# A change to a kernel

A Trainium2 kernel in Tile. Each change is traced through the code before it is run; then its result is given, and at the end why.

## The reference

~~~python
import numpy as np
def setup_inputs():
    batch, m, k, n = 16, 512, 1024, 768
    return {
        "x": np.random.randn(batch, m, k).astype(np.float32),
        "weight": np.random.randn(k, n).astype(np.float32),
        "sub_value": np.random.randn(batch, m, n).astype(np.float32),
    }
def reference(x: np.ndarray, weight: np.ndarray, sub_value: np.ndarray) -> np.ndarray:
    return (np.matmul(x, weight) - sub_value).astype(np.float32)
import numpy as _np_drawn
_drawn = setup_inputs
def setup_inputs():
    _np_drawn.random.seed(147538502)
    return _drawn()
~~~

## The kernel

This version passes the check below.

~~~python
from contextlib import ExitStack
import concourse.bass as bass
import concourse.tile as tile
from concourse import bass_utils, mybir
from concourse._compat import with_exitstack
from concourse.ordered_engine_set import OrderedEngineSet
P = 128
Q = 32
F32 = mybir.dt.float32
F16 = mybir.dt.float16
SEGMENTS = [(0, 1), (1, 7)] + [(at, 8) for at in range(8, 64, 8)]
NX, NSO = 16, 32
N16, NXT, NPT, NPO = 4, 4, 2, 3
N16P, NXTP = 2, 1
TA = 2
CA = 2
LEAD_DVE = 7
LEAD_TURN = 5
EARLY = 4
PER = 6
HEAD = 3
ON_DVE = frozenset(range(10, 60, 6))
HEAD_SLOT = None
LOOP = (4, 6, 10)
TRANSFERS = [
    ('x', 0, 1), ('w', 0, 1), ('x', 1, 1), ('w', 1, 1), ('x', 2, 1), ('w', 2, 1),
    ('x', 3, 2), ('w', 3, 1), ('s', 0, 1), ('x', 5, 3), ('s', 1, 3), ('x', 8, 4),
    ('s', 4, 4), ('x', 12, 4), ('s', 8, 8), ('x', 16, 2), ('x', 18, 6), ('s', 16, 8),
    ('x', 24, 8), ('o', 0, 1), ('o', 1, 7), ('s', 24, 8), ('x', 32, 8), ('s', 32, 8), ('x', 40, 8),
    ('o', 8, 8), ('o', 16, 8), ('s', 40, 8), ('x', 48, 8), ('s', 48, 8), ('x', 56, 8),
    ('o', 24, 8), ('o', 32, 8), ('s', 56, 8), ('o', 40, 8), ('o', 48, 8), ('o', 56, 5),
    ('o', 61, 2), ('o', 63, 1),
]
class Queue:
    def __init__(self, nc, engine):
        self.nc, self.engine, self.ops, self.seen = nc, engine, [], {}
    def add(self, make, waits=(), then=None, always=False):
        need = []
        for sem, value in waits:
            if value > 0 and (always or self.seen.get(sem.name, 0) < value):
                self.seen[sem.name] = value
                need.append((sem, value))
        self.ops.append((make, need, then))
    def emit(self, ops, value=lambda sem, v: v, after=lambda sem: None):
        for make, need, then in ops:
            for sem, v in need[:-1]:
                self.engine.wait_ge(sem, value(sem, v))
                after(sem)
            ins = make()
            if need:
                sem, v = need[-1]
                ins.wait_op(sem, value(sem, v), "sem-ge")
                after(sem)
            if then:
                ins.then_inc(*then)
    def emit_loop(self, bodies):
        first, second = bodies[0], bodies[1]
        sems, firsts, steps = {}, {}, {}
        for one in bodies:
            assert [[s.name for s, _ in n] for _, n, _ in one] == [[s.name for s, _ in n] for _, n, _ in first]
        for make, need, then in first:
            for sem, v in need:
                sems[sem.name] = sem
                firsts.setdefault(sem.name, []).append(v)
        later = {}
        for make, need, then in second:
            for sem, v in need:
                later.setdefault(sem.name, []).append(v)
        grow = {s: later[s][0] - firsts[s][0] for s in firsts}
        for n, one in enumerate(bodies):
            at = {s: iter(v) for s, v in firsts.items()}
            for _, need, _ in one:
                for sem, v in need:
                    assert v == next(at[sem.name]) + n * grow[sem.name]
        for s, v in firsts.items():
            steps[s] = [b - a for a, b in zip(v, v[1:] + [v[0] + grow[s]])]
        regs = {s: self.engine.alloc_register(f"at_{s}") for s in sems}
        for s, r in regs.items():
            self.engine.reg_mov(r, firsts[s][0])
        left = {s: iter(v) for s, v in steps.items()}
        def after(sem):
            step = next(left[sem.name])
            if step:
                self.engine.reg_add(regs[sem.name], regs[sem.name], step)
        with self.nc.Fori(0, len(bodies), engines=OrderedEngineSet([self.engine.engine]), head_slot=HEAD_SLOT):
            self.emit(first, value=lambda sem, v: regs[sem.name], after=after)
@with_exitstack
def kernel_body(
    ctx: ExitStack,
    tc: tile.TileContext,
    x: bass.AP,
    weight: bass.AP,
    sub_value: bass.AP,
    out: bass.AP,
):
    nc = tc.nc
    x_flat = x.flatten_outer_dims()
    sub_flat = sub_value.flatten_outer_dims()
    out_flat = out.flatten_outer_dims()
    M_TOT, K = x_flat.shape
    _, N = weight.shape
    n_mt = M_TOT // P
    NS = N // 2
    KW = K // 2
    n_c = KW // P
    def view(flat, at, n):
        first, size = next(one for one in SEGMENTS if one[0] <= at < sum(one))
        assert at + n <= first + size
        rows = flat[first * P : (first + size) * P].rearrange("(p j) c -> p j c", p=P, j=size)
        return rows[:, at - first : at - first + n]
    w_c = weight.rearrange("(c p r) n -> c p r n", p=P, r=2)
    section = ctx.enter_context(ExitStack())
    section.enter_context(tc.tile_critical(no_gpsimd_drain=True))
    def sbuf(name, shape, dtype):
        return ctx.enter_context(nc.sbuf_tensor(name, shape, dtype)).ap()
    def psum(name, shape, dtype):
        return ctx.enter_context(nc.psum_tensor(name, shape, dtype)).ap()
    ident = sbuf("ident", [P, P], F32)
    ones = sbuf("ones", [P, Q], F32)
    along = sbuf("along", [P, Q], F32)
    across = sbuf("across", [P, Q], F32)
    w_sb = sbuf("w_sb", [P, n_c, 2, N], F16)
    x_ring = sbuf("x_ring", [P, NX, K], F32)
    so_ring = sbuf("so_ring", [P, NSO, N], F32)
    x16_b = sbuf("x16_b", [P, N16, K], F16)
    xt_b = sbuf("xt_b", [P, NXT, K], F16)
    x16p_b = sbuf("x16p_b", [P, N16P, 2, K], F16)
    xtp_b = sbuf("xtp_b", [P, NXTP, 2, K], F16)
    idle_w = sbuf("idle_w", [P, P], F16)
    stub = sbuf("stub", [P, 2], F16)
    mark = sbuf("mark", [P, 1], F32)
    idle_x = sbuf("idle_x", [P, 512], F16)
    pt_b = psum("pt_b", [P, NPT, K], F16)
    po_b = psum("po_b", [P, NPO, 2, 512], F32)
    counter = {}
    for name in ("ident", "idle", "w", "cast", "evac", "pair", "turn", "mul", "finish"):
        counter[name] = tc.alloc_semaphore(name)
    so_far = dict.fromkeys(counter, 0)
    def count(name):
        so_far[name] += 1
        return (counter[name], 1)
    sp, pe = Queue(nc, nc.sync), Queue(nc, nc.tensor)
    act, dve, pool = Queue(nc, nc.scalar), Queue(nc, nc.vector), Queue(nc, nc.gpsimd)
    pool.add(lambda: nc.gpsimd.memset(idle_w, 0.0), then=count("idle"))
    pool.add(lambda: nc.gpsimd.memset(idle_x, 0.0), then=count("idle"))
    dve.add(lambda: nc.vector.memset(ones, 1.0), then=count("ident"))
    dve.add(lambda: nc.vector.memset(ident, 0.0), then=count("ident"))
    dve.add(lambda: nc.vector.tensor_tensor_scan(
        out=along, data0=ones, data1=ones, initial=0.0, op0=mybir.AluOpType.mult, op1=mybir.AluOpType.add,
    ), waits=[(counter["ident"], 1)], then=count("ident"))
    dve.add(lambda: nc.vector.transpose(across, along), waits=[(counter["ident"], 3)], then=count("ident"))
    for a in range(P // Q):
        here = slice(a * Q, (a + 1) * Q)
        dve.add(lambda here=here: nc.vector.tensor_tensor(
            out=ident[here, here], in0=along[here], in1=across[here], op=mybir.AluOpType.is_equal,
        ), waits=[(counter["ident"], 4)], then=count("ident"))
    made = so_far["ident"]
    ready = (counter["pair"], counter["evac"])
    def loaded_matmul(out, weights, moving, start, stop):
        with nc.discard():
            full = nc.tensor.matmul(out, weights, moving, start=start, stop=stop).ins
        return nc.tensor.add_instruction(mybir.InstMatmult(
            name=nc.get_next_instruction_name(), engine=full.engine, ins=list(full.ins), outs=list(full.outs),
            start_tensor_calc=full.start_tensor_calc, stop_tensor_calc=full.stop_tensor_calc,
            tile_size=full.tile_size, tile_position=full.tile_position, ldweights=False,
        ))
    landed = {}
    cast_at, evac_at, pair_at, turn_at, mul_at, finish_at, w_at = {}, {}, {}, {}, {}, {}, {}
    slot = {}
    used = dict.fromkeys(("x16", "xt", "x16p", "xtp", "pt", "po"), 0)
    holder = {}
    def take(pool_name, n, mi):
        b = used[pool_name] % n
        used[pool_name] += 1
        slot[pool_name, mi] = b
        before = holder.get((pool_name, b))
        holder[pool_name, b] = mi
        return b, before
    todo = list(TRANSFERS)
    done = {"w": set(), "x": set(), "s": set(), "o": set(), "cast": set(), "finish": set()}
    staged = {}
    lanes = []
    of_x, of_s, of_o = {}, {}, {}
    known = set()
    def lane(tag):
        for one in lanes:
            if one["tags"] <= known:
                break
        else:
            one = {"sem": tc.alloc_semaphore(f"lane{len(lanes)}"), "value": 0, "tags": set()}
            lanes.append(one)
        one["value"] += 16
        one["tags"].add(tag)
        return one["sem"], one["value"]
    def issue():
        nonlocal known
        while todo:
            kind, at, n = todo[0]
            span = set(range(at, at + n))
            old = {t - NX if kind == "x" else t - NSO for t in span}
            need, by = {
                "w": (set(), "o"),
                "x": ({t for t in old if t >= 0}, "cast"),
                "s": ({t for t in old if t >= 0}, "o"),
                "o": (span, "finish"),
            }[kind]
            if not need <= done[by]:
                return
            todo.pop(0)
            done[kind] |= span
            if kind == "w":
                first = NSO - 2 * (n_c - at)
                st = so_ring[:, first : first + 2]
                sem, value = lane((kind, at))
                sp.add(lambda st=st, at=at: nc.sync.dma_start(out=st, in_=w_c[at]), then=(sem, 16))
                for r in range(2):
                    dve.add(
                        lambda at=at, r=r, st=st: nc.vector.tensor_copy(out=w_sb[:, at, r], in_=st[:, r]),
                        waits=[(sem, value)], then=count("w"),
                    )
                    staged[first + r] = so_far["w"]
                w_at[at] = so_far["w"]
                continue
            ring, size, flat = {
                "x": (x_ring, NX, x_flat), "s": (so_ring, NSO, sub_flat), "o": (so_ring, NSO, out_flat)
            }[kind]
            here = ring[:, at % size : at % size + n]
            there = view(flat, at, n)
            waits = []
            if kind == "x" and need:
                waits.append((counter["cast"], max(cast_at[t] for t in need)))
                last = max(need, key=lambda t: cast_at[t])
                known |= {tag for t, tag in of_x.items() if t in cast_at and cast_at[t] <= cast_at[last]}
            if kind == "s":
                for t in need:
                    waits.append(landed["o", t])
                    known.add(of_o[t])
                for t in span:
                    if t % NSO in staged:
                        waits.append((counter["w"], staged.pop(t % NSO)))
                        known |= {("w", c) for c in w_at if w_at[c] <= waits[-1][1]}
            if kind == "o":
                waits.append((counter["finish"], max(finish_at[t] for t in need)))
                known |= {of_s[t] for t in finish_at if finish_at[t] <= max(finish_at[u] for u in need)}
            sem, value = lane((kind, at))
            for t in span:
                landed[kind, t] = (sem, value)
                {"x": of_x, "s": of_s, "o": of_o}[kind][t] = (kind, at)
            if kind == "o":
                here, there = there, here
            sp.add(lambda here=here, there=there: nc.sync.dma_start(out=here, in_=there), waits, (sem, 16))
    def cast(mi):
        assert mi in done["x"]
        done["cast"].add(mi)
        x_in = x_ring[:, mi % NX]
        first = mi - mi % 2
        waits = [landed["x", mi]]
        if first in ON_DVE:
            if mi == first:
                b, before = take("x16p", N16P, mi)
                if before is not None:
                    waits.append((counter["pair"], pair_at[before]))
            to = x16p_b[:, slot["x16p", first], mi - first]
        else:
            b, before = take("x16", N16, mi)
            if before is not None:
                waits.append((counter["turn"], turn_at[before]))
            to = x16_b[:, b]
        act.add(lambda: nc.scalar.copy(out=to, in_=x_in), waits, count("cast"))
        cast_at[mi] = so_far["cast"]
        issue()
    def transposes(mi):
        def one(c):
            def f():
                waits = []
                if c == 0:
                    b, before = take("pt", NPT, mi)
                    waits.append((counter["cast"], cast_at[mi]))
                    if before is not None:
                        waits.append((counter["evac"], evac_at[before]))
                b = slot["pt", mi]
                words = pt_b[:, b].bitcast(F32)[:, c * P : (c + 1) * P]
                from_ = x16_b[:, slot["x16", mi]].bitcast(F32)[:, c * P : (c + 1) * P]
                last = c == n_c - 1
                pe.add(lambda: nc.tensor.transpose(words, from_, ident), waits, count("turn") if last else None)
                if last:
                    turn_at[mi] = so_far["turn"]
                    waits = [(counter["turn"], turn_at[mi])]
                    if mi - mi % 2 == EARLY:
                        if mi == EARLY:
                            take("xtp", NXTP, mi)
                        to = xtp_b[:, slot["xtp", EARLY], mi - EARLY]
                    else:
                        d, before = take("xt", NXT, mi)
                        if before is not None:
                            waits.append((counter["mul"], mul_at[before]))
                        to = xt_b[:, d]
                    act.add(lambda: nc.scalar.copy(out=to, in_=pt_b[:, b]), waits, count("evac"))
                    evac_at[mi] = so_far["evac"]
            return f
        return [one(c) for c in range(n_c)]
    def transposes_dve(mi):
        x16 = x16p_b[:, slot["x16p", mi]].bitcast(F32).rearrange("p j (c q) -> p (j c) q", c=n_c)
        blocks = [(a, b) for a in range(P // Q) for b in range(P // Q)]
        def one(n, a, b):
            def f():
                waits = []
                if n == 0:
                    d, before = take("xtp", NXTP, mi)
                    waits.append((counter["cast"], cast_at[mi + 1]))
                    if before is not None:
                        waits.append((counter["mul"], mul_at[before + 1]))
                xt = xtp_b[:, slot["xtp", mi]].bitcast(F32).rearrange("p j (c m) -> p (j c) m", c=n_c)
                last = n == len(blocks) - 1
                dve.add(lambda: nc.vector.transpose(
                    xt[b * Q : (b + 1) * Q, :, a * Q : (a + 1) * Q],
                    x16[a * Q : (a + 1) * Q, :, b * Q : (b + 1) * Q],
                ), waits, count("pair") if last else None)
                if last:
                    pair_at[mi] = so_far["pair"]
            return f
        return [one(n, a, b) for n, (a, b) in enumerate(blocks)]
    def matmuls(mi, c):
        first = mi - mi % 2
        on_dve = first in ON_DVE or first == EARLY
        waits = []
        if c == 0:
            b, before = take("po", NPO, mi)
            if on_dve:
                waits.append((counter["pair"], pair_at[first]))
            if not on_dve:
                waits.append((counter["evac"], evac_at[mi]))
            elif mi == first:
                waits.append((counter["evac"], evac_at[mi + 1 if mi == EARLY else mi - 1]))
            if before is not None:
                waits.append((counter["finish"], finish_at[before]))
        if mi < HEAD:
            waits.append((counter["w"], w_at[c]))
        xt = xtp_b[:, slot["xtp", first], mi - first] if on_dve else xt_b[:, slot["xt", mi]]
        po = po_b[:, slot["po", mi]]
        for r in range(2):
            weights = xt[:, 2 * P * c + r : 2 * P * (c + 1) : 2]
            pe.add(lambda weights=weights: nc.tensor.ldweights(weights, tile_position=(0, 0)), [w for w in waits if w[0] in ready])
            waits = [w for w in waits if w[0] not in ready]
            for h in range(2):
                last = c == n_c - 1 and r == 1 and h == 1
                pe.add(lambda r=r, h=h, weights=weights: loaded_matmul(
                    po[:, h, :NS],
                    weights,
                    w_sb[:, c, r, h * NS : (h + 1) * NS],
                    start=(c == 0 and r == 0),
                    stop=(c == n_c - 1 and r == 1),
                ), waits, count("mul") if last else None)
                waits = []
        if c == n_c - 1:
            mul_at[mi] = so_far["mul"]
    def finish(mi):
        assert mi in done["s"]
        done["finish"].add(mi)
        o = so_ring[:, mi % NSO].rearrange("p (h n) -> p h n", h=2)
        po = po_b[:, slot["po", mi]]
        dve.add(lambda: nc.vector.tensor_tensor(
            out=o, in0=po[:, :, :NS], in1=o, op=mybir.AluOpType.subtract
        ), [landed["s", mi], (counter["mul"], mul_at[mi])], count("finish"))
        finish_at[mi] = so_far["finish"]
        issue()
    issue()
    def idle(n):
        pe.add(lambda: nc.tensor.ldweights(idle_w, tile_position=(0, 0)), [(counter["idle"], 2)])
        for _ in range(n):
            pe.add(lambda: loaded_matmul(po_b[:, NPO - 1, 0], idle_w, idle_x, start=True, stop=True))
    def lead(mi):
        return LEAD_DVE if mi - mi % 2 in ON_DVE else TA + CA
    def transpose_tile(mi):
        for f in transposes(mi):
            f()
    idle(13)
    cast(0)
    pe.add(lambda: loaded_matmul(po_b[:, NPO - 1, 0], idle_w, idle_x, start=True, stop=True), [(counter["ident"], made)])
    transpose_tile(0)
    idle(5)
    matmuls(0, 0)
    cast(1)
    transpose_tile(1)
    idle(4)
    matmuls(0, 1)
    matmuls(1, 0)
    matmuls(1, 1)
    cast(2)
    transpose_tile(2)
    idle(3)
    matmuls(0, 2)
    matmuls(1, 2)
    for c in range(3):
        matmuls(2, c)
    cast(3)
    transpose_tile(3)
    for mi in range(HEAD):
        matmuls(mi, 3)
        finish(mi)
    cast(HEAD + 1)
    transpose_tile(HEAD + 1)
    ahead = HEAD + TA
    if EARLY is not None:
        cast(HEAD + 2)
        tr = transposes(HEAD + 2)
        for c in range(n_c):
            matmuls(HEAD, c)
            for f in tr[2 * c : 2 * c + 2] if c < 2 else []:
                f()
        finish(HEAD)
        ahead += 1
    if EARLY is not None:
        pool.add(lambda: nc.gpsimd.memset(mark, 0.0), [(counter["evac"], evac_at[EARLY + 1])], count("pair"))
        pair_at[EARLY] = so_far["pair"]
    for mi in range(ahead, n_mt):
        if mi - lead(mi) <= HEAD:
            cast(mi)
    waiting = []
    marks = {}
    for mi in range(HEAD + (EARLY is not None), n_mt):
        marks[mi] = len(pe.ops)
        if LOOP and mi >= LOOP[0] and (mi - LOOP[0]) % LOOP[1] == 0 and mi <= LOOP[0] + LOOP[1] * LOOP[2]:
            pe.seen.clear()
        t = mi + TA
        tr = transposes(t) if ahead <= t < n_mt and t - t % 2 not in ON_DVE else []
        for c in range(n_c):
            matmuls(mi, c)
            if tr:
                tr[c]()
        for t in range(max(mi, ahead), n_mt + 2 * (EARLY is not None)):
            if t - (lead(t) if t < n_mt else LEAD_DVE) == mi:
                cast(t) if t < n_mt else act.add(
                    lambda t=t: nc.scalar.copy(out=stub[:, t - n_mt : t - n_mt + 1], in_=ident[:, :1]), [(counter["ident"], made)], count("cast")
                )
        finish(mi)
        if mi + LEAD_TURN in ON_DVE:
            waiting += transposes_dve(mi + LEAD_TURN)
        for f in waiting[:PER]:
            f()
        del waiting[:PER]
    assert not todo
    marks[n_mt] = len(pe.ops)
    for q in (sp, pool, act, dve):
        q.emit(q.ops)
    first, size, times = LOOP
    pe.emit(pe.ops[: marks[first]])
    ends = [marks[first + size * n] for n in range(times + 1)]
    pe.emit_loop([pe.ops[a:b] for a, b in zip(ends, ends[1:])])
    pe.emit(pe.ops[ends[-1] :])
    left = [one for one in lanes if not one["tags"] <= known]
    last = next(one for one in left if of_o[n_mt - 1] in one["tags"])
    for one in left:
        if one is not last:
            nc.sync.wait_ge(one["sem"], one["value"])
    section.close()
    with tc.tile_critical(sync_engine=mybir.EngineType.SP, no_gpsimd_drain=True):
        nc.sync.wait_ge(last["sem"], last["value"])
_INS = ['x', 'weight', 'sub_value']
_OUTS = [((16, 512, 768), 'float32')]
def kernel(**inputs):
    import numpy as _np
    import concourse.bacc as _bacc
    import concourse.tile as _tile
    from concourse import mybir as _mybir
    from concourse.bass_utils import run_bass_kernel_spmd as _run
    nc = _bacc.Bacc("TRN2", target_bir_lowering=False, num_devices=1)
    arrays, args = {}, []
    for name in _INS:
        a = _np.ascontiguousarray(inputs[name])
        if a.dtype.kind in "iu":
            a = a.astype(_np.int64)
        arrays[f"in_{name}_dram"] = a
        args.append(nc.dram_tensor(f"in_{name}_dram", a.shape, _mybir.dt.from_np(a.dtype), kind="ExternalInput").ap())
    for i, (shape, dtype) in enumerate(_OUTS):
        dt = _mybir.dt.from_np(_np.dtype(dtype))
        args.append(nc.dram_tensor(f"out_{i}_dram", shape, dt, kind="ExternalOutput").ap())
    with _tile.TileContext(nc) as tc:
        kernel_body(tc, *args)
    r = _run(nc, [arrays], core_ids=[0])
    got = tuple(r.results[0][f"out_{i}_dram"] for i in range(len(_OUTS)))
    return got[0]
~~~

## The check

Each version is built for the chip and then run in the instruction-level simulator with its race detector on. The run must end, and the outputs must be finite and agree with the reference within bounds. A version can fail by a data race, a semaphore race, a deadlock, NaN or inf, wrong values, a read of memory that it has not written, or a refusal by the build. The simulator fills memory that was never written with NaN and refuses most reads of bytes that still belong to an earlier tile. Tile gives a tile its slot at its first write; tiles of one tag take their slots in the order in which the code first writes them, while other ready work may be reordered; a deadlock over slots is found when the kernel is built. The race detector takes semaphore waits and drains, with what follows from them, as order. Queue order serves between TensorE's matmuls and transposes, except in the row-tile case below; on another engine it does not order a compute instruction's write after an earlier compute instruction's read, whatever the distance. It also counts as data races, when nothing orders them, two engines on one PSUM bank and 32-partition quadrant, reads included; two matmuls from different row tiles of one tiling mode into one bank and quadrant; and two Pool instructions in which different Q7 cores both read or both write the same 16 partitions, the cores being counted from each operand's start partition. A wait on an engine's compute instruction covers its earlier compute instructions. Most reads of SBUF or PSUM bytes last written under another tensor's name are refused, padding included.

## Change 1, to the kernel above

~~~diff
--- before.py
+++ after.py
@@ -19,6 +19,7 @@
 EARLY = 4
 PER = 6
 HEAD = 3
+PARTS = (15, 14, 12, 8, 4, 75)
 ON_DVE = frozenset(range(10, 60, 6))
 HEAD_SLOT = None
 LOOP = (4, 6, 10)
@@ -248,7 +249,18 @@
                 {"x": of_x, "s": of_s, "o": of_o}[kind][t] = (kind, at)
             if kind == "o":
                 here, there = there, here
-            sp.add(lambda here=here, there=there: nc.sync.dma_start(out=here, in_=there), waits, (sem, 16))
+            if (kind, at) != ("o", 0):
+                sp.add(lambda here=here, there=there: nc.sync.dma_start(out=here, in_=there), waits, (sem, 16))
+                continue
+            cut, low = N - 16, 0
+            sp.add(lambda: nc.sync.dma_start(out=here[:, :, :cut], in_=there[:, :, :cut]), waits, (sem, 16))
+            for part in PARTS:
+                one, high = lane((kind, at)), low + part
+                sp.add(lambda low=low, high=high: nc.sync.dma_start(
+                    out=here[low:high, :, cut:], in_=there[low:high, :, cut:]
+                ), then=(one[0], 16))
+                low = high
+            assert low == P
     def cast(mi):
         assert mi in done["x"]
         done["cast"].add(mi)
~~~

### Trace

**Step 1. The diff in order.**
- Hunk 1 adds `PARTS = (15, 14, 12, 8, 4, 75)`, used only in `issue`.
- Hunk 2 leaves every transfer but `('o', 0)` on the old `sp.add`. For `('o', 0)` it queues one DMA over columns `:cut` with the old waits, then six DMAs over columns `cut:` in partition bands. Each band takes its own `lane` and has no waits. It touches the store of tile 0, `so_ring`, lane semaphores, and the names `here`, `there`, `cut`, `low`.

**Step 2. Sizes.** 15+14+12+8+4+75 = 128, so `assert low == P` holds. `cut` = 768 - 16 = 752. The segment of tile 0 is `(0, 1)`, so the intended shapes are [128, 1, 752] and [band, 1, 16]. The bands are [0,15), [15,29), [29,41), [41,49), [49,53), [53,128). They are disjoint and cover the tile. No new SBUF or PSUM appears.

**Step 3. Lanes taken.** `lane` reuses a lane only if `one["tags"] <= known`. The main piece has just added `("o", 0)` to its lane, and that tag is not yet known, so that lane is refused. Each band likewise takes a different lane, either one whose tags are all known or a new one. Within this call, then, no two of the seven DMAs share a semaphore.

**Step 4. What the later code waits for.** `landed["o", 0]` holds only the main piece's `(sem, value)`. The load `('s', 32, 8)` reuses slots 0..7 and waits on `landed["o", 0]` and on that of tiles 1..7, then adds `("o", 0)` to `known`. The bands have no direct wait. Would the later store `('o', 1, 7)`, which runs over 128 partitions and so 16 engines, cover them? The Trainium skill says a completion increment lands only after every earlier write from its SDMA engine, which argues for the chip. The check counts semaphore waits and what follows from them, and whether it credits this is not shown. This is left as a possible fault while the next place is traced.

**Step 5. Binding of the lambdas.** The old line uses `lambda here=here, there=there:`, which freezes both views. The new lines are `lambda: nc.sync.dma_start(out=here[:, :, :cut], in_=there[:, :, :cut])` and `lambda low=low, high=high: ...`. Both leave `here` and `there` free. `Queue.add` only stores `make`; it is called in `emit`, after all scheduling. The views used are therefore the last ones bound in that call of `issue`. Is `('o', 0)` the last transfer of its call to reach the assignment of `here`?

**Step 6. Which call pops `('o', 0)`.** It stands behind `('x', 24, 8)`, which needs casts 8..15.
- `cast(7)` before the main loop completes 2..7, so `('x', 18, 6)` goes out, then `('s', 16, 8)`. The head of `todo` is then `('x', 24, 8)`.
- `lead` is 4 for ordinary tiles and 7 for pairs starting in `ON_DVE` (10, 16, 22, ...).
- Cast 8 comes at mi = 4, 9 at 5, 10 before the loop, 11 at 4, 12 at 8, 13 at 9, 14 at 10 and 15 at 11.

So `issue()` inside `cast(15)`, at mi = 11, pops `('x', 24, 8)`. By then `done["finish"]` is {0..10}.

**Step 7. The rest of that call.**
- `('o', 0, 1)`: its need {0} is met. The seven lambdas are queued.
- `('o', 1, 7)`: its need 1..7 is met. `here` and `there` are rebound and swapped, and the old style of lambda freezes them.
- `('s', 24, 8)`: `old` is -8..-1, so the need is empty. `here = so_ring[:, 24:32]` and `there = view(sub_flat, 24, 8)`, with no swap.
- `('x', 32, 8)`: needs casts 16..23. Cast 16 came at mi = 9 and 17 at 10, but 18 comes only at 14. The function returns before rebinding.

So the cells of this call end as `here` = ring slots 24..31 [128, 8, 768] and `there` = `sub_flat` for tiles 24..31.

**Step 8. What the seven DMAs do at emission.** The main one becomes a load of `sub_value` into `so_ring[:, 24:32, :752]`. The bands become loads into `so_ring[low:high, 24:32, 752:]`. Shapes agree on both sides and SBUF is a legal DMA destination, so the build has no reason in these lines to refuse. Two consequences follow: rows 0..127 of the output are stored by nothing, and slots 24..31 receive two sets of writes.

**Step 9. Order of the two sets of writes.** The queue on SP is: seven stray loads, the store of 1..7, then the true `('s', 24, 8)` load over slots 24..31 in full. The true load's waits are on `counter["w"]` from `staged`, for the weight copies. None of the stray loads' lane semaphores is waited on in front of it. The Trainium skill states that two DMAs through the same engine or queue are not ordered in their writes; only the completion semaphore orders them. So two DMAs write the same bytes with nothing between them.

**Step 10. Neighbours of that finding.** The main stray load waits for finish 0, which stands on DVE behind all eight weight copies out of slots 24..31, so the staged weights are not clobbered. Later, `finish(24)` waits on `landed["s", 24]`, the true load, and then reads and rewrites slot 24 in place. The question of step 4 changes too: the bands no longer read slot 0, so that particular overlap disappears. Slot 0 is simply overwritten by `('s', 32, 8)` without having been stored.

**Step 11. Weighing.** Two faults are certain from the printed lines. The unordered double write of `so_ring` slots 24..31 arises during the run. The missing first 128 output rows, which would keep unwritten DRAM contents, show only when outputs are compared. The race is met first. The residual doubt is whether the detector credits order between DMAs on one SP queue; the unwritten output rows, as NaN, would still be a fault. The forecast is a data race on `so_ring`.

Verdict before the run: it fails with a data race (chance of passing: 3 in 100).

### Result

The version failed with a data race.

~~~text
RaceCondition: Single-core race (core 0)
WRITE(so_ring) without proper synchronization with prior op WRITE(so_ring) that updates lane6 to 32, but this WRITE only waited on lane6 >= 16. Both are SDMA packets (numbered per (queue, engine) ring, over the whole run, in the order their producers registered them): prior is packets on HWDGE queue of SP (qSPDynamicHW) engines 0,1,2,3,4,5,6,7,8,9,10,11,12,13,14,15 (#19 on engine 0); current is packets on HWDGE queue of SP (qSPDynamicHW) engines 0,1,2,3,4,5,6,7,8,9,10,11,12,13,14,15 (#27 on engine 0): same ring (engine 0), but no packet from #19 up to (not including) #27 carries DMB or WB, and [cut]
Prior Instruction I-76 :  SP DMACopy wait:S[finish]>=1 out=[dt.float32@so_ring_set+18432:[[24576, 128], [768, 8], [1, 752]]] in=[dt.float32@in_sub_value_dram_set+2359296:[[768, 1024], [1, 1], [1, 752]]] queue=qSPDynamicHW mode=Copy oob_is_err=True cce_op=AluOpType.bypass single_packet=False ant_dge_precooked=False  update:S[lane6]+=16
Current Instruction I-91 :  SP DMACopy wait:S[w]>=8 out=[dt.float32@so_ring_set+18432:[[24576, 128], [1, 6144]]] in=[dt.float32@in_sub_value_dram_set+2359296:[[6144, 128], [1, 6144]]] queue=qSPDynamicHW mode=Copy oob_is_err=True cce_op=AluOpType.bypass single_packet=False ant_dge_precooked=True  update:S[lane1]+=16
~~~

## Trying a fix

Step 9's fault: I-76 is the stray main piece (`lane6` to 32), I-91 the true `('s', 24, 8)` load, waiting on `w` >= 8; the message is cut. Steps 5 and 7 hold. Repair must freeze both views in both lambdas and give step 4's bands waits before slot 0 is reloaded.

~~~diff
--- before.py
+++ after.py
@@ -236,4 +236,5 @@
                 for t in need:
                     waits.append(landed["o", t])
+                    waits += landed.get(("bands", t), [])
                     known.add(of_o[t])
                 for t in span:
@@ -254,8 +255,9 @@
                 continue
             cut, low = N - 16, 0
-            sp.add(lambda: nc.sync.dma_start(out=here[:, :, :cut], in_=there[:, :, :cut]), waits, (sem, 16))
+            sp.add(lambda here=here, there=there: nc.sync.dma_start(out=here[:, :, :cut], in_=there[:, :, :cut]), waits, (sem, 16))
             for part in PARTS:
                 one, high = lane((kind, at)), low + part
-                sp.add(lambda low=low, high=high: nc.sync.dma_start(
+                landed.setdefault(("bands", at), []).append(one)
+                sp.add(lambda low=low, high=high, here=here, there=there: nc.sync.dma_start(
                     out=here[low:high, :, cut:], in_=there[low:high, :, cut:]
                 ), then=(one[0], 16))
~~~

The seven DMAs now store tile 0, so the stray writes to slots 24..31 vanish and all 128 rows are written. `('s', 32, 8)` waits for the main piece and all six bands before it overwrites slot 0, and before `("o", 0)` becomes known and their lanes can be reused. The waits name DMAs queued earlier on SP, so no cycle arises. Small risks remain in the narrow 16-column pieces and the added lane semaphores; passing is likely. Chance of passing: 93 in 100.

The patched version passed the check.

The run confirms that the patched version passes the check; it was not run on a chip. The patch cures the fault and keeps the change: seven DMAs store tile 0. It gives up any overlap of `('s', 32, 8)` with unfinished bands. The band waits were never run alone, so the run does not prove that they are needed. No other new lambda in `issue` leaves a rebound view free.

## Why change 1 failed

The rule comes from the Trainium skill's DMA page: a shared queue or engine does not order the writes of two DMAs, and a completion semaphore does. Before the change, `lambda here=here, there=there:` froze the views of the store of tile 0.

A chip is harmed too: output rows 0 to 127 have no store left. The two racing writes carry the same `sub_value` data, so they spoil a result only if the stray one lands after `finish(24)`. No run shows either effect.

The trace in hindsight. The forecast of a data race on `so_ring` was right. Steps 5 to 7 decided it: late binding, then the walk of `issue` to the last rebinding at `('s', 24, 8)`. Step 9 gave the pair of writes.

The result settles step 11's doubt: queue order on SP earns no credit here for these two writes. Step 4's doubt, whether `('o', 1, 7)` would cover the bands, stays open; the patched version adds direct waits instead. Step 8's unstored rows are gone in the patched version, whose lambdas bind the store's views. That those rows would read as NaN was not run.

To carry over. When a change adds lambdas to a deferred queue inside a loop that rebinds their names, check each captured name for a default argument, and walk the loop to the last rebinding to see which buffer the instruction will really use.
